# A change to a kernel

A Trainium2 kernel in Tile. Each change is traced through the code before it is run; then its result is given, and at the end why.

## The inputs

From the reference program:

~~~python
D_MODEL = 1024
BATCH = 1
SEQ = 1024
DEPTH = 1
DEC_BATCH = 8
DEC_SEQ = 4
PAST_LEN = 4096
PAGE_SIZE = 128
ATTN_WIDTH = D_MODEL // 2
HEAD_DIM = 64
N_HEADS = ATTN_WIDTH // HEAD_DIM
N_KV_HEADS = 2
GROUP = N_HEADS // N_KV_HEADS
KV_WIDTH = N_KV_HEADS * HEAD_DIM
WINDOW = 128
POOL_WIDTH = D_MODEL - ATTN_WIDTH
POOL_WINDOWS = (2, 4, 8, 16)
N_POOL_GROUPS = len(POOL_WINDOWS)
POOL_GROUP_WIDTH = POOL_WIDTH // N_POOL_GROUPS
POOL_STATE = max(POOL_WINDOWS) - 1
IN_WIDTH = ATTN_WIDTH + 2 * KV_WIDTH + POOL_WIDTH
MIX_WIDTH = ATTN_WIDTH + POOL_WIDTH
D_FF = ((8 * D_MODEL + 3 * 256 - 1) // (3 * 256)) * 256
PLE_DIM = 256
EPS = 1e-6
kernel_name = "hymba_pool_swa_sink_decoder_step"
_drawn_inputs = setup_inputs
def setup_inputs(seed: int = 0) -> dict:
    key = jax.random.key(seed)
    ks = jax.random.split(key, 24)
    f32 = jnp.float32
    def nrm(k, shape, scale):
        return jax.random.normal(k, shape, f32) * scale
    def gain(k, shape):
        return 1.0 + 0.1 * jax.random.normal(k, shape, f32)
    return {
        "x_prompt": nrm(ks[0], (BATCH, SEQ, D_MODEL), 1.0),
        "x_sample": nrm(ks[1], (DEC_BATCH, DEC_SEQ, D_MODEL), 1.0),
        "p_prompt": nrm(ks[2], (DEPTH, BATCH, SEQ, PLE_DIM), 1.0),
        "p_sample": nrm(ks[3], (DEPTH, DEC_BATCH, DEC_SEQ, PLE_DIM), 1.0),
        "cache_k": nrm(ks[4], (DEPTH, DEC_BATCH, WINDOW, N_KV_HEADS, HEAD_DIM), 1.0),
        "cache_v": nrm(ks[5], (DEPTH, DEC_BATCH, WINDOW, N_KV_HEADS, HEAD_DIM), 1.0),
        "state_pool": nrm(ks[6], (DEPTH, DEC_BATCH, POOL_STATE, POOL_WIDTH), 1.0),
        "norm_mix_pre": gain(ks[7], (DEPTH, D_MODEL)),
        "norm_mix_post": gain(ks[8], (DEPTH, D_MODEL)),
        "norm_ffn_pre": gain(ks[9], (DEPTH, D_MODEL)),
        "norm_ffn_post": gain(ks[10], (DEPTH, D_MODEL)),
        "w_in": nrm(ks[11], (DEPTH, D_MODEL, IN_WIDTH), D_MODEL ** -0.5),
        "w_out": nrm(ks[12], (DEPTH, MIX_WIDTH, D_MODEL), MIX_WIDTH ** -0.5),
        "attn_sinks": nrm(ks[13], (DEPTH, N_HEADS), 0.5),
        "w_pool": nrm(ks[14], (DEPTH, N_POOL_GROUPS, POOL_GROUP_WIDTH, POOL_GROUP_WIDTH), POOL_GROUP_WIDTH ** -0.5),
        "pool_scale": gain(ks[15], (DEPTH, POOL_WIDTH)),
        "w_gate": nrm(ks[16], (DEPTH, D_MODEL, D_FF), D_MODEL ** -0.5),
        "w_up": nrm(ks[17], (DEPTH, D_MODEL, D_FF), D_MODEL ** -0.5),
        "w_down": nrm(ks[18], (DEPTH, D_FF, D_MODEL), D_FF ** -0.5),
        "w_ple": nrm(ks[19], (DEPTH, PLE_DIM, D_MODEL), PLE_DIM ** -0.5),
        "w_ple_gate": nrm(ks[20], (DEPTH, D_MODEL, D_MODEL), D_MODEL ** -0.5),
    }
def setup_inputs(seed=0):
    import zlib
    import numpy as np
    out = dict(_drawn_inputs(seed))
    spreads = {}
    factors = {'attn_sinks': 8.0}
    for name, (base, spread) in spreads.items():
        noise = np.random.default_rng([zlib.crc32(name.encode()), seed]).standard_normal(out[name].shape)
        drawn = base * np.exp(spread * noise) if base else spread * noise
        out[name] = __import__('jax').numpy.asarray(drawn.astype(out[name].dtype))
    for name, factor in factors.items():
        out[name] = (out[name] * factor).astype(out[name].dtype)
    return out
~~~

## The kernel

This version passes the check below. Parts that the changes do not touch are left out, as marked.

~~~python
from contextlib import ExitStack
import numpy as np
import concourse.bass as bass
import concourse.tile as tile
from concourse import mybir
from concourse._compat import with_exitstack
from concourse.masks import make_identity
F32 = mybir.dt.float32
F32R = mybir.dt.float32r
AF = mybir.ActivationFunctionType
ALU = mybir.AluOpType
AX = mybir.AxisListType
P = 128
D = 1024
KC = D // P
SEQ = 1024
NDEC, DSEQ = 8, 4
T = SEQ + NDEC * DSEQ
G = 3
N = T // G
NS = (N,) * G
OFF = tuple(N * g for g in range(G + 1))
NX = N
TB = 3
WIN = 128
NB = SEQ // WIN
PW = (2, 4, 8, 16)
PST = 15
FFC = 22
SLAB = 4
NSLAB = FFC // SLAB
REST = FFC - SLAB * NSLAB
AHEAD = 3
LOOK = 4
PLE = 256
EPS = 1e-6
NEG = -1.0e30
UPRE = 16
UEXT = PST + DSEQ
ULEN = UPRE + SEQ + NDEC * UEXT
W_PAIRS = 4
W_RAW = 3
WARM = 8
A_SLOTS = 30
@with_exitstack
def trunk_kernel(
# ... lines 47 to 62 left out
    sink_d,
    masks,
    dmask,
    pfix,
# ... lines 67 to 77 left out
):
    nc = tc.nc
    te, ve, se, ge = nc.tensor, nc.vector, nc.scalar, nc.gpsimd
    cpool = ctx.enter_context(tc.tile_pool(name="cpool", bufs=1))
    wpool = ctx.enter_context(tc.tile_pool(name="wpool", bufs=1))
    apool = ctx.enter_context(tc.tile_pool(name="apool", bufs=1))
    spool = ctx.enter_context(tc.tile_pool(name="spool", bufs=2))
    psum = ctx.enter_context(tc.tile_pool(name="psum", bufs=8, space=bass.MemoryType.PSUM))
    dpool = ctx.enter_context(tc.tile_pool(name="dpool", bufs=1, space=bass.MemoryType.DRAM))
    cnt = [0]
    def nm(s):
        cnt[0] += 1
        return f"{s}{cnt[0]}"
    def act_tile(shape, dt=F32, s="a"):
        return apool.tile(shape, dt, tag="a", bufs=A_SLOTS, name=nm(s))
    def half(g, dt=F32, s="h"):
        return act_tile([P, 4, NS[g]], dt, s)
    pinned = [False]
    def mt(out, src):
        ins = te.transpose(out, src, ident)
        if pinned[0]:
            tc.keep_in_program_order(ins)
    def mm(*args, **kw):
        ins = te.matmul(*args, **kw)
        if pinned[0]:
            tc.keep_in_program_order(ins)
    def bank():
        return psum.tile([P, 512], F32, tag="b", name=nm("b"))
    def tmp(n, s="t", dt=F32):
        return spool.tile([P, n], dt, tag="tmp", bufs=6, name=nm(s), padded_shape=[P, NX])
    def const(shape, src=None, s="c", dt=F32):
        t = cpool.tile(shape, dt, name=nm(s))
        if src is not None:
            nc.scalar.dma_start(t, src)
        return t
# ... lines 113 to 123 left out
    ge.memset(ones, 1.0)
    ones_r = const([P, P], dt=F32R)
    ge.tensor_copy(ones_r, ones)
    epst = const([P, 1])
# ... lines 128 to 130 left out
    def fix(ins):
        if fixed[0]:
            tc.keep_in_program_order(ins)
    def split(hi, lo, src):
        fix(se.copy(hi, src))
        fix(ve.tensor_tensor(lo, src, hi.bitcast(F32), op=ALU.subtract))
    raws, pairs = {}, {}
    def w_load(j):
        if j >= len(plan) or j in raws:
            return
        src, shape = plan[j]
        t = wpool.tile(shape, F32, tag="wr", bufs=W_RAW, name=nm("wr"))
        nc.sync.dma_start(t, src)
        raws[j] = t
    def w_tile(shape, s):
        return wpool.tile(shape, F32R, tag="wp", bufs=2 * W_PAIRS, name=nm(s))
    def w_split(j):
        if j >= len(plan) or j in pairs:
            return
        w_load(j)
        shape = plan[j][1]
        hi, lo = w_tile(shape, "wh"), w_tile(shape, "wl")
        split(hi, lo, raws[j])
        pairs[j] = (hi, lo)
    lazy = [False]
    def weights(j, ahead=W_PAIRS - 1):
        for i in range(j, j + (0 if lazy[0] else ahead) + 1):
            w_split(i)
            w_load(i + 1)
        return pairs[j]
    def add_plan(src, shape):
        plan.append((src, shape))
        return len(plan) - 1
    U0 = [add_plan(w_in[6 + c], [P, KC, P]) for c in range(4)]
    WK = add_plan(w_in[0], [P, KC, P])
    WV = add_plan(w_in[1], [P, KC, P])
    WQ = [add_plan(w_in[2 + c], [P, KC, P]) for c in range(4)]
    WOP = [add_plan(w_out_a[1, j], [P, 4, 256]) for j in range(2)]
    WOA, WO = [[], []], [[None] * 4, [None] * 4]
# ... lines 170 to 174 left out
    ITEMS = []
    def item(kind, *js):
        ITEMS.append((kind, js))
        return len(ITEMS) - 1
    def direct_item(src, shape=(P, KC, P)):
        return item("direct", add_plan(src, list(shape)))
    def half_item(src):
        return item("half", add_plan(src, [P, KC, P]))
    def small_item(src):
        return item("small", add_plan(src, [P, 2, 256]))
    def seven_items(a1, a2, small=None):
        jg = direct_item(a1)
        more = () if small is None else (small_item(small),)
        ju = half_item(a2)
        return (jg, ju, item("sums", jg, ju), *more)
    STEPS = []
    def step(kind, *args):
        STEPS.append((kind, args))
    def s_one(s, i):
        c = SLAB * s + i
        step("one", s, i, (direct_item(w_gu[c, 0]), direct_item(w_gu[c, 1])))
    def s_pair(s, i):
        c = SLAB * s + i
        step("pair", s, i, seven_items(w_gu[c, 0], w_gu[c, 1]))
    def s_dn_one(s, *ts):
        for t in ts:
            step("dn_one", s, t, direct_item(w_dn[s, t // 2, t % 2]))
    def s_dn_pair(s, j):
        step("dn_pair", s, j, seven_items(w_dn[s, j, 0], w_dn[s, j, 1]))
    def s_dn_rest(*gs):
        step("dn_rest", gs, [direct_item(w_dl[j], (P, REST, 512)) for j in range(2)])
# ... lines 206 to 240 left out
    LATE = (6, 7, *range(6))
# ... lines 242 to 247 left out
    def two_in_one(shape):
        t = w_tile([P, 2, shape[1] * shape[2]], "w2")
        return tuple(t[:, h, :].rearrange("p (a b) -> p a b", a=shape[1]) for h in range(2))
    def need(k, ahead=LOOK):
        for i in range(len(made), min(k + ahead + 1, len(ITEMS))):
# ... lines 253 to 261 left out
            elif kind == "small":
# ... lines 263 to 265 left out
                made[i] = hl
            else:
                made[i] = w_sums(*(raws[ITEMS[j][1][0]] for j in js))
            for kind, js in ITEMS[i + 1 : i + 3]:
                if kind != "sums":
                    w_load(js[0])
        return made[k]
    def gemm(ps, ops, start=True, stop=True):
        last = len(ops) - 1
        for i, (wh, wl, xh, xl) in enumerate(ops):
            mm(ps, wh, xh, start=start and i == 0, stop=False)
            mm(ps, wh, xl, start=False, stop=False)
            mm(ps, wl, xh, start=False, stop=stop and i == last)
    def ops8(w, xs):
        wh, wl = w
        return [
            (wh[:, k, :], wl[:, k, :], xs[k // 4][0][:, k % 4, :], xs[k // 4][1][:, k % 4, :])
            for k in range(KC)
        ]
    def rstd_steps(acc):
        n = acc.shape[1]
        sm = bank()
        for i in range(TB):
            at = min(i * P, n - P)
            mm(sm[:, i : i + 1], acc[:, at : at + P], ones[:, 0:1], start=True, stop=True)
        sd = spool.tile([P, TB], F32, tag="sd", name=nm("sd"))
        fix(se.activation(sd, sm[:, :TB], AF.Sqrt, bias=epst, scale=1.0 / D))
        fix(ve.reciprocal(sd, sd))
        hl = spool.tile([P, 2, TB], F32R, tag="hl", name=nm("hl"))
# ... lines 295 to 298 left out
        for h in range(2):
            dg = dg2[:, h]
            fix(
                ve.tensor_tensor(
                    dg, diag, hl[:, h].bitcast(F32).unsqueeze(2).to_broadcast([P, TB, P]), op=ALU.mult
                )
            )
# ... lines 306 to 308 left out
        for h in range(2):
            mm(ps[:, :n], ones_r, dgs[h][:, :n], start=h == 0, stop=h == 1)
        return ps[:, :n]
    def acc_rows():
        t = act_tile([P, 4, NX], s="acc")
        return [t[:, g, : NS[g]] for g in range(G)]
    def sum_halves(sqs, acc, eng=ve):
        a, b = sqs
        fix(eng.tensor_tensor(a, a, b, op=ALU.add))
        fix(eng.tensor_tensor(a[:, 0:2, :], a[:, 0:2, :], a[:, 2:4, :], op=ALU.add))
        fix(eng.tensor_tensor(acc, a[:, 0, :], a[:, 1, :], op=ALU.add))
    def bc4(r):
        return r.unsqueeze(1).to_broadcast([P, 4, r.shape[1]])
    def load(dst, src):
        tc.keep_in_program_order(nc.sync.dma_start(dst, src))
    tc.keep_in_program_order(se.activation(const([P, 1]), epst, AF.Sqrt))
    warm = bank()
    for _ in range(WARM):
        te.matmul(warm[:, :P], ones, ones, start=True, stop=True)
    xr = {}
    def x_load(g, h, n=1):
        xr[g, h] = half(g, s="xr")
        for c in range(0, 4, 4 // n):
            cs = slice(c, c + 4 // n)
            k = slice(4 * h + c, 4 * h + c + 4 // n)
            load(xr[g, h][:, cs, :], x[:, k, OFF[g] : OFF[g + 1]])
    xs, acc1, r1 = [[None] * 2 for _ in range(G)], acc_rows(), [None] * G
    def x_operand(g, h):
        t = xr[g, h]
        hi, lo = half(g, F32R), half(g, F32R)
        for c in range(4):
            gc = gn[:, 0, 4 * h + c : 4 * h + c + 1]
            fix(se.activation(hi[:, c, :], t[:, c, :], AF.Identity, scale=gc))
            fix(
                ve.scalar_tensor_tensor(
                    lo[:, c, :], t[:, c, :], gc, hi[:, c, :].bitcast(F32), op0=ALU.mult, op1=ALU.subtract
                )
            )
        xs[g][h] = hi, lo
    def x_squares(g):
        for h in range(2):
            fix(se.activation(xr[g, h], xr[g, h], AF.Square))
    def x_sums(g):
        sum_halves([xr[g, h] for h in range(2)], acc1[g])
    def u_load(c, h):
        j = U0[c]
        if h == 0:
            shape = plan[j][1]
            raws[j] = act_tile(shape) if c == 3 else wpool.tile(shape, F32, tag="wr", bufs=W_RAW, name=nm("wr"))
        load(raws[j][:, 4 * h : 4 * h + 4, :], plan[j][0][:, 4 * h : 4 * h + 4, :])
    def u_split(c, h):
        j = U0[c]
        if h == 0:
            pairs[j] = w_tile(plan[j][1], "wh"), w_tile(plan[j][1], "wl")
        split(*(t[:, 4 * h : 4 * h + 4, :] for t in pairs[j]), raws[j][:, 4 * h : 4 * h + 4, :])
# ... lines 364 to 373 left out
    x_load(1, 1)
    fixed[0] = True
    u_split(0, 0)
    x_operand(0, 0)
# ... lines 378 to 393 left out
    wpl = wpool.tile([P, 4, P], F32, tag="wr", bufs=W_RAW, name="wpl")
    nc.sync.dma_start(wpl, w_pool)
    mixp, mixa = [None] * G, [None] * G
    def mix_tiles(g):
        return half(g, F32R, "mh"), half(g, F32R, "ml")
# ... lines 399 to 407 left out
    def toks(a, g):
        lo, hi = UPRE + OFF[g], UPRE + min(SEQ, OFF[g + 1])
        parts = [(a[:, lo:hi], slice(0, hi - lo))]
        if hi - lo < NS[g]:
            d = a[:, UPRE + SEQ : ULEN].rearrange("p (b t) -> p b t", t=UEXT)
            parts.append((d[:, :, PST:], slice(hi - lo, NS[g])))
        return parts
    def like(a, v):
        return a.rearrange("p (b t) -> p b t", t=DSEQ) if len(v.shape) == 3 else a
    us, ups = [], {}
    for c in range(4):
# ... lines 419 to 421 left out
    def u_decode(c):
        return us[c][:, UPRE + SEQ : ULEN].rearrange("p (b t) -> p b t", t=UEXT)
    def u_prod(c, g, h):
        if h == 0:
            ups[c, g] = bank()
        ps = ups[c, g][:, : NS[g]]
        wh, wl = pairs[U0[c]]
        xh, xl = xs[g][h]
        for k in range(4):
            mm(ps, wh[:, 4 * h + k, :], xh[:, k, :], start=h == 0 and k == 0, stop=False)
            mm(ps, wh[:, 4 * h + k, :], xl[:, k, :], start=False, stop=False)
        for k in range(4):
            mm(ps, wl[:, 4 * h + k, :], xh[:, k, :], start=False, stop=h == 1 and k == 3)
    def u_evict(c, g):
        for v, cols in toks(us[c], g):
            fix(ve.tensor_tensor(v, like(ups[c, g][:, cols], v), like(r1[g][:, cols], v), op=ALU.mult))
    def u_norm(steps, g):
        try:
            next(steps)
        except StopIteration as e:
            fix(se.copy(acc1[g], e.value))
            r1[g] = acc1[g]
    pinned[0] = True
    norms = [None] * G
    norms[0] = rstd_steps(acc1[0])
# ... lines 447 to 450 left out
    u_norm(norms[0], 0)
    x_sums(1)
    u_prod(1, 1, 0)
    x_operand(2, 0)
    u_norm(norms[0], 0)
    for c in range(4):
        u_evict(c, 0)
        if c >= 2:
            u_prod(c, 1, 0)
    fixed[0] = False
    x_operand(2, 1)
    for c in range(4):
        u_prod(c, 1, 1)
    norms[1] = rstd_steps(acc1[1])
    u_norm(norms[1], 1)
    for h in range(2):
        u_prod(0, 2, h)
    u_norm(norms[1], 1)
    x_squares(2)
    x_sums(2)
    for c in range(4):
        u_evict(c, 1)
        se.copy(u_decode(c)[:, :, 0:PST], stt[:, c])
    split(wplh, wpll, wpl)
    norms[2] = rstd_steps(acc1[2])
    u_norm(norms[2], 2)
    for h in range(2):
        u_prod(1, 2, h)
    u_norm(norms[2], 2)
    u_evict(0, 2)
    u_evict(1, 2)
    for c in (2, 3):
        for h in range(2):
            u_prod(c, 2, h)
        u_evict(c, 2)
    def u_pool(c):
        ue, dec = us[c], u_decode(c)
        ge.tensor_copy(ppo[:, c, :], ue[:, UPRE + SEQ - PST : UPRE + SEQ])
        ge.tensor_copy(pso[:, c], dec[:, :, DSEQ:UEXT])
        s = ue
        two = [act_tile([P, ULEN]) for _ in range(min(2, c + 1))]
        for sh in range(c + 1):
            k = 1 << sh
            s2 = two[sh % 2]
            lo = 2 * k - 1
            ge.tensor_tensor(s2[:, lo:ULEN], s[:, lo:ULEN], s[:, lo - k : ULEN - k], op=ALU.add)
            s = s2
        ge.tensor_tensor(s[:, UPRE : UPRE + 16], s[:, UPRE : UPRE + 16], pfx[:, c, :], op=ALU.mult)
        for g in range(G):
            if mixp[g] is None:
                mixp[g] = mix_tiles(g)
            hi, lo = mixp[g]
            for (sv, cols), (uv, _) in zip(toks(s, g), toks(ue, g)):
                ve.scalar_tensor_tensor(sv, sv, 1.0 / PW[c], uv, op0=ALU.mult, op1=ALU.subtract)
                split(like(hi[:, c, cols], sv), like(lo[:, c, cols], sv), sv)
    def u_mix(c):
        for g in range(G):
            ps = bank()
            hi, lo = mixp[g][0][:, c, :], mixp[g][1][:, c, :]
            gemm(ps[:, : NS[g]], [(wplh[:, c, :], wpll[:, c, :], hi, lo)])
            gc = psc[:, c : c + 1]
            se.activation(hi, ps[:, : NS[g]], AF.Identity, scale=gc)
            ve.scalar_tensor_tensor(lo, ps[:, : NS[g]], gc, hi.bitcast(F32), op0=ALU.mult, op1=ALU.subtract)
    qkv = []
    def project(i, j, g):
        ps = bank()
        gemm(ps[:, : NS[g]], ops8(weights(j), xs[g]))
        ve.tensor_tensor(qkv[i][:, OFF[g] : OFF[g + 1]], ps[:, : NS[g]], r1[g], op=ALU.mult)
    PROJ = [WK, WV, *WQ]
    for i, j in enumerate(PROJ):
        qkv.append(act_tile([P, T]))
        for g in range(G) if j != WQ[-1] else (2, 0):
            project(i, j, g)
        if i < 4:
            u_pool(i)
        if 1 <= i < 5:
            u_mix(i - 1)
    kT, vT, qT = qkv[0], qkv[1], qkv[2:]
    nc.scalar.dma_start(pp_o, ppo)
    nc.scalar.dma_start(ps_o, pso)
    misc = act_tile([P, 6, P])
    qd, am, vdec = misc[:, 0, :], misc[:, 1:5, :], misc[: NDEC * DSEQ, 5, :]
    for c in range(4):
        n = NDEC * DSEQ
        ge.tensor_copy(qd[:, c * n : (c + 1) * n], qT[c][:, SEQ:])
    ys = [[half(g, s="y"), None] for g in range(G)]
    nc.scalar.dma_start(am, masks)
    nskp, nskd = const([P, 8]), const([P, 2])
    ge.tensor_scalar(nskp, skp, -1.0, None, op0=ALU.mult)
    ge.tensor_scalar(nskd, skd, -1.0, None, op0=ALU.mult)
    vtok, vmix = act_tile([P, NB, P]), act_tile([P, NB, P])
    def v_turned():
        for h in range(2):
            ps = bank()
            for i in range(4):
                b = 4 * h + i
                mt(ps[:, i * P : (i + 1) * P], vT[:, b * P : (b + 1) * P])
            v = ps.rearrange("p (b c) -> p b c", c=P)
            se.copy(vtok[:, 4 * h : 4 * h + 4, :], v)
            ge.tensor_copy(vmix[0:64, 4 * h : 4 * h + 4, :], vtok[0:64, 4 * h : 4 * h + 4, :])
        ge.tensor_copy(vmix[64:P, 1:NB, :], vtok[64:P, 0 : NB - 1, :])
        ps = bank()
        mt(ps[: NDEC * DSEQ, :P], vT[:, SEQ:])
        se.copy(vdec, ps[: NDEC * DSEQ, :P])
        nc.scalar.dma_start(kp_o, kT[:, SEQ - WIN : SEQ])
        nc.scalar.dma_start(vp_o, vtok[:, NB - 1, :])
    def put(o, lo_tok, n):
        v = o[:, : 4 * n].rearrange("p (c t) -> p c t", t=n)
        at = lo_tok
        while at < lo_tok + n:
            g = max(i for i in range(G) if OFF[i] <= at)
            m = min(lo_tok + n, OFF[g + 1]) - at
            if mixa[g] is None:
                mixa[g] = mix_tiles(g)
            hi, lo = mixa[g]
            src = v[:, :, at - lo_tok : at - lo_tok + m]
            dst = slice(at - OFF[g], at - OFF[g] + m)
            se.copy(hi[:, :, dst], src)
            ve.tensor_tensor(lo[:, :, dst], src, hi[:, :, dst].bitcast(F32), op=ALU.subtract)
            at += m
    def softmax(*parts):
        scale = 0.125
        held = []
        for t, nh, sk, nsk in parts:
            mx = spool.tile([P, nh], F32, tag="mx", name=nm("mx"))
            fix(ve.tensor_reduce(mx, t, axis=AX.X, op=ALU.max))
            nmx = spool.tile([P, nh], F32, tag="nmx", name=nm("nmx"))
            fix(ve.scalar_tensor_tensor(nmx, mx, -scale, nsk, op0=ALU.mult, op1=ALU.min))
            es = spool.tile([P, nh], F32, tag="es", name=nm("es"))
            fix(ve.tensor_tensor(es, sk, nmx, op=ALU.add))
            held.append((nmx, es))
        sums = []
        for (t, nh, _, _), (nmx, es) in zip(parts, held):
            se.activation(es, es, AF.Exp)
            sm = spool.tile([P, nh], F32, tag="sm", name=nm("sm"))
            for c in range(nh):
                se.activation(
                    t[:, c, :], t[:, c, :], AF.Exp, bias=nmx[:, c : c + 1], scale=scale, accum_out=sm[:, c : c + 1]
                )
            sums.append(sm)
        for (t, nh, _, _), (_, es), sm in zip(parts, held, sums):
            fix(ve.tensor_tensor(sm, sm, es, op=ALU.add))
            fix(ve.reciprocal(sm, sm))
            nk = t.shape[2]
            ge.tensor_tensor(t, t, sm.unsqueeze(2).to_broadcast([P, nh, nk]), op=ALU.mult)
    def m4(i):
        return am[:, i, :].unsqueeze(1).to_broadcast([P, 4, WIN])
    def v4(a):
        return a.rearrange("p (c k) -> p c k", k=WIN)
    def scores(b, now_=True):
        t = act_tile([P, 8, WIN])
        nk = 2 * WIN if b else WIN
        lo = b * WIN + WIN - nk
        at = WIN * 4 // nk
        both = [[bank() for _ in range(4 // at)] for _ in range(2)]
        for c in range(4):
            for kv in range(2):
                rows = slice(64 * kv, 64 * kv + 64)
                i = c % at
                mm(
                    both[kv][c // at][:, i * nk : (i + 1) * nk],
                    qT[c][rows, b * WIN : (b + 1) * WIN],
                    kT[rows, lo : lo + nk],
                    start=True,
                    stop=True,
                )
        for kv in range(2):
            tk = t[:, 4 * kv : 4 * kv + 4, :]
            for i, ps in enumerate(both[kv]):
                tc_ = tk[:, i * at : (i + 1) * at, :]
                v = ps.rearrange("p (c k) -> p c k", k=nk)
                if b:
                    m = am[:, 0, :].unsqueeze(1).to_broadcast([P, at, WIN])
                    se.copy(tc_, v[:, :, :WIN])
                    ve.copy_predicated(tc_, m.bitcast(mybir.dt.int32), v[:, :, WIN:])
                else:
                    ve.tensor_tensor(tc_, v, m4(1), op=ALU.add)
        if now_:
            weigh(t)
        return t
    def weigh(t):
        for kv in range(2):
            hs = slice(4 * kv, 4 * kv + 4)
            softmax((t[:, hs, :], 4, skp[:, hs], nskp[:, hs]))
    def turned(b, t):
        ptc = act_tile([P, 8, WIN])
        ptp = act_tile([P, 8, WIN]) if b else None
        for kv in range(2):
            ps = bank()
            hs = slice(4 * kv, 4 * kv + 4)
            for c in range(4):
                mt(ps[:, c * P : (c + 1) * P], t[:, 4 * kv + c, :])
            fix(ve.tensor_tensor(ptc[:, hs, :], v4(ps), m4(2), op=ALU.mult))
            if b:
                fix(ve.tensor_tensor(ptp[:, hs, :], v4(ps), m4(3), op=ALU.mult))
        return ptc, ptp
    def values(b, parts):
        ptc, ptp = parts
        sides = [(kv, slice(64 * kv, 64 * kv + 64), slice(4 * kv, 4 * kv + 4)) for kv in range(2)]
        if not b:
            o = bank()
            for kv, cols, hs in sides:
                mm(o[cols, :], vtok[:, b, cols], ptc[:, hs, :], start=True, stop=True)
            put(o, 0, WIN)
            return
        q = [slice(0, 64), slice(64, P)]
        os_ = [bank() for _ in range(2)]
        for i, v in enumerate((vmix, vtok)):
            for kv, cols, hs in sides:
                mm(os_[i][cols, :256], v[:, b, cols], ptc[:, hs, q[i]], start=True, stop=False)
        for i in range(2):
            for kv, cols, hs in sides:
                mm(os_[i][cols, :256], vtok[q[i], b - 1, cols], ptp[q[i], hs, q[i]], start=False, stop=True)
        for i in range(2):
            put(os_[i], b * WIN + 64 * i, 64)
    ckt = act_tile([P, NDEC, WIN])
    cvt = act_tile([P, NDEC, P])
    dmt = act_tile([P, NDEC * WIN + NDEC * DSEQ])
    nc.sync.dma_start(ckt, ck)
    nc.sync.dma_start(cvt, cv)
    nc.sync.dma_start(dmt, dmask)
    NK = NDEC * WIN + NDEC * DSEQ
    def dscores():
        ts = [act_tile([P, 1, NK]) for _ in range(2)]
        for lo, n in ((0, 512), (512, 512), (1024, NDEC * DSEQ)):
            for kv in range(2):
                rows = slice(64 * kv, 64 * kv + 64)
                ps = bank()
                if lo < 1024:
                    k = ckt[rows].rearrange("p b w -> p (b w)")[:, lo : lo + n]
                else:
                    k = kT[rows, SEQ:]
                mm(ps[:, :n], qd[rows], k, start=True, stop=True)
                ve.tensor_tensor(ts[kv][:, 0, lo : lo + n], ps[:, :n], dmt[:, lo : lo + n], op=ALU.add)
        softmax(*((ts[kv], 1, skd[:, kv : kv + 1], nskd[:, kv : kv + 1]) for kv in range(2)))
        return ts
    def dturned(t):
        pt = act_tile([P, NDEC + 1, P])
        for lo in (0, 4, 8):
            ps = bank()
            n = min(4, NDEC + 1 - lo)
            if lo < 8:
                for i in range(n):
                    mt(ps[:, i * P : (i + 1) * P], t[:, 0, (lo + i) * P : (lo + i + 1) * P])
                se.copy(pt[:, lo : lo + n, :], ps.rearrange("p (b c) -> p b c", c=P))
            else:
                mt(ps[: NDEC * DSEQ, :P], t[:, 0, 1024:])
                se.copy(pt[: NDEC * DSEQ, 8, :], ps[: NDEC * DSEQ, :P])
        return pt
    def dvalues(pts, o):
        sides = [slice(64 * kv, 64 * kv + 64) for kv in range(2)]
        def own(a, b):
            return a.rearrange("p (h r) -> p h r", h=4)[:, :, DSEQ * b : DSEQ * (b + 1)]
        for pt, cols in zip(pts, sides):
            mm(o[cols, :P], vdec[:, cols], pt[: NDEC * DSEQ, 8, :], start=True, stop=False)
        for b in range(NDEC):
            for pt, cols in zip(pts, sides):
                mm(own(o[cols, :P], b), cvt[:, b, cols], own(pt[:, b, :], b), start=False, stop=b == NDEC - 1)
    def out_pool(m, g):
        wh, wl = weights(WOP[m // 2], 1)
        cols = slice((m % 2) * P, (m % 2 + 1) * P)
        ps = bank()
        hi, lo = mixp[g]
        gemm(ps[:, : NS[g]], [(wh[:, k, cols], wl[:, k, cols], hi[:, k, :], lo[:, k, :]) for k in range(4)])
        se.copy(ys[g][0][:, m, :], ps[:, : NS[g]])
    acc = acc_rows()
    def squares_into(acc_g, src, first, eng=ve):
        if first:
            se.activation(acc_g, src, AF.Square)
        else:
            sq = tmp(src.shape[-1], "sq")
            se.activation(sq, src, AF.Square)
            eng.tensor_tensor(acc_g, acc_g, sq, op=ALU.add)
    def out_attn(m, g):
        wh, wl = weights(WOA[g != 2][m // 2], 1)
        cols = slice((m % 2) * P, (m % 2 + 1) * P)
        ps = bank()
        hi, lo = mixa[g]
        gemm(ps[:, : NS[g]], [(wh[:, k, cols], wl[:, k, cols], hi[:, k, :], lo[:, k, :]) for k in range(4)])
        yv = ys[g][0][:, m, :]
        ve.tensor_tensor(yv, yv, ps[:, : NS[g]], op=ALU.add)
        squares_into(acc[g], yv, m == 0)
        se.activation(yv, yv, AF.Identity, scale=gn[:, 1, m : m + 1])
    def out_proj(m, g):
        w = weights(WO[g != 2][m], int(g == 2 and m < KC - 1))
        ps = bank()
        if ys[g][1] is None:
            ys[g][1] = half(g, s="y")
        gemm(ps[:, : NS[g]], ops8(w, [mixa[g], mixp[g]]))
        se.activation(ys[g][1][:, m - 4, :], ps[:, : NS[g]], AF.Identity, scale=gn[:, 1, m : m + 1])
        squares_into(acc[g], ps[:, : NS[g]], False)
    pool = [(out_pool, m, g) for h in (0, 2) for g in (2, 0, 1) for m in (h, h + 1)]
    fill = pool[:9]
    for i in range(4):
        fill += [(out_attn, i, 2), (out_proj, 4 + i, 2)]
    fill += pool[9:]
    def filler(n):
        for _ in range(n):
            if fill:
                f, *at = fill.pop(0)
                f(*at)
    order = [6, 7, 5, 0, 1, 2, 3, 4]
    v_turned()
    fixed[0] = True
    td = dscores()
    fixed[0] = False
    t = scores(order[0], False)
    project(5, WQ[-1], 1)
    filler(1)
    od = bank()
    pts = [dturned(td[0])]
    filler(1)
    pts.append(dturned(td[1]))
    weigh(t)
    filler(1)
    ahead = scores(order[1])
    dvalues(pts, od)
    put(od, SEQ, NDEC * DSEQ)
    kse = act_tile([P, NDEC, WIN])
    ge.tensor_copy(kse[:, :, : WIN - DSEQ], ckt[:, :, DSEQ:])
    ge.tensor_copy(kse[:, :, WIN - DSEQ :], kT[:, SEQ:].rearrange("p (b t) -> p b t", t=DSEQ))
    nc.scalar.dma_start(ks_o, kse)
    nc.scalar.dma_start(vs_o, cvt[DSEQ:, :, :])
    nc.scalar.dma_start(vn_o, vdec)
    for a, b in zip(order, order[1:] + [None]):
        fixed[0] = lazy[0] = b is None
        t2 = ahead or (None if b is None else scores(b))
        ahead = None
        filler(1)
        parts = turned(a, t)
# ... lines 781 to 793 left out
    x1d = [[dpool.tile([P, 4, NS[g]], F32, name=nm("x1d")) for _ in range(2)] for g in range(G)]
# ... lines 795 to 798 left out
    def turn(n):
        now[0] += n
        for ch in [ch for ch in chains if ch[2]] or list(chains):
            while ch in chains and ch[1] <= now[0]:
                try:
                    load, wait = next(ch[0])
                except StopIteration:
                    chains.remove(ch)
                    break
                dve[0] = max(dve[0], now[0]) + load / share[0]
                ch[1] = dve[0] + wait
    def chain(steps, wait=0, alone=False):
        chains.append([steps, now[0] + wait, alone])
    def finish(ch_list):
        for ch in ch_list:
            for _ in ch[0]:
                pass
            chains.remove(ch)
    def ffn_steps(g):
        r = yield from rstd_steps(acc[g])
        for yh, xh in zip(ys[g], x1[g]):
            ve.tensor_tensor(yh, yh, bc4(r), op=ALU.mult)
            ve.tensor_tensor(xh, xh, yh, op=ALU.add)
            se.activation(yh, xh, AF.Square)
            yield 20, 0
        yield 0, 13
# ... lines 825 to 827 left out
        for h in range(2):
# ... lines 829 to 835 left out
            if (g, h) == (1, 0):
                t_sum("T1", f7, ys[0], ys[1], flat(ys))
                yield 20, 0
            else:
                op = f_operand(ys[g][h], g)
                yield 10, 0
                if g == 2:
                    nc.sync.dma_start(fsd[h], ys[g][h])
                    fs[2].append(op)
                else:
                    f7[f"B{h + 1}{g + 1}"] = op
        if g == 1:
# ... lines 848 to 850 left out
    def flat(t):
        return t[0][0], t[0][1], t[1][0], t[1][1]
    def f_operand(src, g):
        hi, lo = half(g, F32R, "fh"), half(g, F32R, "fl")
        split(hi, lo, src)
        return hi, lo
    f7 = {}
    fsd = [dpool.tile([P, 4, N], F32, name=nm("fsd")) for _ in range(2)]
    def t_sum(name, b7, c0, c1, to):
        (b11, b21), (b12, b22) = c0, c1
        o11, o21, o12, o22 = to
        out, a, b = {
            "T1": (o11, b12, b11),
            "T3": (o12, b22, b12),
            "T2": (o22, b22, o11),
            "T4": (o21, b21, o22),
        }[name]
        ve.tensor_tensor(out, a, b, op=ALU.subtract)
        b7[name] = f_operand(out, 0)
    pinned[0] = True
    chain(ffn_steps(2), 8, alone=True)
    for m in range(4):
        for g in (0, 1):
# ... lines 874 to 902 left out
    def ops4(w, x):
        return [(w[0][:, k, :], w[1][:, k, :], x[0][:, k, :], x[1][:, k, :]) for k in range(4)]
    def quarter(w, h):
        return tuple(t[:, 4 * h : 4 * h + 4, :] for t in w)
    def product(w, x):
        ps = bank()
        gemm(ps[:, :N], ops4(w, x))
        turn(12)
        return ps[:, :N]
    def direct(w, xs2):
        ps = bank()
        gemm(ps[:, :N], ops8(w, xs2))
        turn(24)
        return ps[:, :N]
    def add(out, a, ps):
        ve.tensor_tensor(out, a, ps, op=ALU.add)
    def seven(items, x7, done):
        ig, iu, is_ = items[:3]
        wg = need(ig)
        p1 = tmp(N, "p1")
        se.copy(p1, product(quarter(wg, 0), x7["B11"]))
        c11 = tmp(N, "c11")
        add(c11, p1, product(quarter(wg, 1), x7["B21"]))
# ... lines 926 to 944 left out
    def hid_put(g, s, i, ht):
        if (g, s) not in hid:
            if s < NSLAB:
                hid[g, s] = half(g, F32R, "hid"), half(g, F32R, "hid")
            else:
                t = half(g, F32R, "hid")
                hid[g, s] = t[:, :REST, :], t[:, REST : 2 * REST, :]
        hi, lo = hid[g, s]
        split(hi[:, i, :], lo[:, i, :], ht)
    def h_operand(name, src):
        t = act_tile([P, 2, 2, N], F32R, "hp")
        split(t[:, 0], t[:, 1], src)
        h7[name] = t[:, 0], t[:, 1]
    def h_sum(name, out, a, b):
        ve.tensor_tensor(out, a, b, op=ALU.subtract)
        h_operand(name, out)
# ... lines 961 to 973 left out
    def do_pair(s, i, items):
        t = {}
        def done(which, c):
            t[which] = c
            if which in ("C11", "C12"):
                se.activation(c, c, AF.Silu)
            if which == "C21" and i == 0:
                finish(list(chains))
                for g in (0, 1) if s < NSLAB else ():
                    hidf[g] = half(g, s="hf")
            for g, a, b in ((0, "C21", "C11"), (1, "C22", "C12")):
                if which == ("C21", "C12")[g]:
                    if s < NSLAB:
                        ve.tensor_tensor(hidf[g][:, i, :], t[a], t[b], op=ALU.mult)
                    else:
                        ve.tensor_tensor(t[a], t[a], t[b], op=ALU.mult)
                        hid_put(g, s, i, t[a])
# ... lines 991 to 993 left out
    def do_one(s, i, items):
        if (s, i) == (AHEAD, 0):
            do_reload_sums()
        sl = tmp(N, "sl")
        se.activation(sl, direct(need(items[0]), fs[2]), AF.Silu)
        ve.tensor_tensor(sl, sl, direct(need(items[1]), fs[2]), op=ALU.mult)
        hid_put(2, s, i, sl)
    def o_add(g, m, ps):
        if os_[g] is None:
            os_[g] = [half(g, s="o") for h in range(2)]
        o = os_[g][m // 4][:, m % 4, :]
        if (g, m) not in begun:
            begun.add((g, m))
            se.copy(o, ps)
        else:
            ve.tensor_tensor(o, o, ps, op=ALU.add)
        return o
    begun = set()
    def do_dn_one(s, t, it):
        wh, wl = need(it)
        hi, lo = hid[2, s]
        for r in range(2):
            ps = bank()
            gemm(ps[:, :N], [(wh[:, 2 * c + r, :], wl[:, 2 * c + r, :], hi[:, c, :], lo[:, c, :]) for c in range(SLAB)])
            turn(12)
            o_add(2, 4 * (t % 2) + 2 * (t // 2) + r, ps[:, :N])
    accp = {}
    def do_dn_pair(s, j, items):
        ia, ib, is_ = items
        for at, which, h, x in (
            (1, ia, 0, "B11"),
            (2, ia, 1, "B21"),
# ... lines 1026 to 1030 left out
        ):
            w = need(which)
            w = w if h is None else w[h] if which == is_ else quarter(w, h)
            xh, xl = h7[x]
            if at not in accp:
                accp[at] = half(0, s="ap")
            for r in range(2):
                ps = bank()
                gemm(ps[:, :N], [(w[0][:, 2 * c + r, :], w[1][:, 2 * c + r, :], xh[:, c, :], xl[:, c, :]) for c in range(2)])
                turn(6)
                o = accp[at][:, 2 * j + r, :]
                if s:
                    ve.tensor_tensor(o, o, ps[:, :N], op=ALU.add)
                else:
                    se.copy(o, ps[:, :N])
    def do_combine():
        finish(list(chains))
        fixed[0] = False
        for a, b in ((2, 1), (1, 6), (7, 1), (1, 5), (1, 3), (4, 7), (7, 5)):
            ve.tensor_tensor(accp[a], accp[a], accp[b], op=ALU.add)
        os_[0] = [accp[2], accp[4]]
        os_[1] = [accp[1], accp[7]]
        for g in (0, 1):
            begun.update((g, m) for m in range(KC))
    osd = [dpool.tile([P, 4, N], F32, name=nm("osd")) for _ in range(2)]
    def do_spill():
        finish(list(chains))
        share[0] = 0.9
    def do_spill_sums():
        for d, t in zip(osd, os_[2]):
            nc.sync.dma_start(d, t)
    def do_reload():
        fixed[0] = True
        def steps():
            ts = [half(2, s="fr") for h in range(2)]
            for h in range(2):
                nc.sync.dma_start(ts[h], fsd[h])
            yield 0, 75
            for h in range(2):
                fs[2][h] = f_operand(ts[h], 2)
                yield 10, 12
        chain(steps())
    def do_reload_sums():
        os_[2] = [half(2, s="o") for _ in range(2)]
        for d, t in zip(osd, os_[2]):
            nc.sync.dma_start(t, d)
    x2 = [[None] * 2 for _ in range(G)]
    x2s = [None] * G
    x27 = {}
    pls = [None] * G
    x2d = [[dpool.tile([P, 4, NS[g]], F32, name=nm("x2d")) for _ in range(2)] for g in range(2)]
    acc3 = []
    def do_dn_rest(gs, its):
        if not acc3:
            acc3.extend(acc_rows())
        for g in gs:
            hi, lo = hid[g, NSLAB]
            for m in range(KC):
                wh, wl = need(its[m // 4], 1)
                cols = slice((m % 4) * P, (m % 4 + 1) * P)
                ps = bank()
                gemm(ps[:, :N], [(wh[:, c, cols], wl[:, c, cols], hi[:, c, :], lo[:, c, :]) for c in range(REST)])
                turn(6)
                squares_into(acc3[g], o_add(g, m, ps[:, :N]), m == 0)
        if 2 in gs:
            chain(one_steps(), 40)
        else:
            share[0] = 0.5
            chain(pair_steps(), 19)
    def x2_steps(g, operand):
        for h in range(2):
            x2[g][h] = half(g, s="x2")
            nc.sync.dma_start(x2[g][h], x1d[g][h])
        r = yield from rstd_steps(acc3[g])
        for h in range(2):
            yh, xh = os_[g][h], x2[g][h]
            ve.tensor_tensor(yh, yh, bc4(r), op=ALU.mult)
            for c in range(4):
                k = 4 * h + c
                ve.scalar_tensor_tensor(
                    xh[:, c, :], yh[:, c, :], gn[:, 3, k : k + 1], xh[:, c, :], op0=ALU.mult, op1=ALU.add
                )
                if c % 2:
                    yield 12, 0
            operand(g, h, xh)
            yield 10, 0
    def pl_load(g):
        pl = half(g, F32R, "pl")
        pls[g] = pl[:, 0:2, :], pl[:, 2:4, :]
        raw = act_tile([P, 2, NS[g]])
        nc.sync.dma_start(raw, p[:, :, OFF[g] : OFF[g + 1]])
        split(*pls[g], raw)
    def pair_operand(g, h, xh):
        nc.sync.dma_start(x2d[g][h], xh)
        if (g, h) != (1, 0):
            x27[f"B{h + 1}{g + 1}"] = f_operand(xh, g)
    def pair_steps():
        for g in (0, 1):
            pl_load(g)
        for g in (0, 1):
            yield from x2_steps(g, pair_operand)
        for name in ("T1", "T2", "T4", "T3"):
            t_sum(name, x27, x2[0], x2[1], flat(os_))
            yield 15, 10
    def one_steps():
        x2s[2] = []
        yield from x2_steps(2, lambda g, h, xh: x2s[2].append(f_operand(xh, g)))
        pl_load(2)
        yield 6, 0
    def embed(wp, xm, m, g, sg):
        wh, wl = need(wp)
        ph, pl = pls[g]
        cols = slice((m % 2) * P, (m % 2 + 1) * P)
        pp = bank()
        gemm(pp[:, :N], [(wh[:, k, cols], wl[:, k, cols], ph[:, k, :], pl[:, k, :]) for k in range(2)])
        turn(6)
        ve.tensor_tensor(sg, sg, pp[:, :N], op=ALU.mult)
        yo = tmp(N, "yo")
        ve.tensor_tensor(yo, sg, xm, op=ALU.add)
        nc.sync.dma_start(y_o[:, m, OFF[g] : OFF[g + 1]], yo)
    xm = [None] * 2
    def do_ple_pair(i, items):
        if i % 2 == 0:
            for g in (0, 1):
                xm[g] = half(g, s="xm")
                nc.sync.dma_start(xm[g], x2d[g][i // 2])
        def done(which, c):
            r, g = (int(a) - 1 for a in which[1:])
            m = 2 * i + r
            se.activation(c, c, AF.Sigmoid)
            embed(items[3], xm[g][:, m % 4, :], m, g, c)
        seven(items, x27, done)
    def do_ple_one(m, wp, w):
        if m == LATE[0]:
            finish(list(chains))
        sg = tmp(N, "sg")
        se.activation(sg, direct(need(w), x2s[2]), AF.Sigmoid)
        embed(wp, x2[2][m // 4][:, m % 4, :], m, 2, sg)
    do = {
        "one": do_one,
        "pair": do_pair,
        "dn_one": do_dn_one,
        "dn_pair": do_dn_pair,
        "dn_rest": do_dn_rest,
        "combine": do_combine,
        "spill": do_spill,
        "spill_sums": do_spill_sums,
        "reload": do_reload,
        "ple_pair": do_ple_pair,
        "ple_one": do_ple_one,
    }
    for kind, args in STEPS:
        if kind == "ple_pair" and args[0] == 0:
            finish(list(chains))
            share[0] = 0.5
        do[kind](*args)
_OUTS = [
    ("y", (P, KC, T)),
    ("kp", (P, WIN)),
    ("vp", (P, P)),
    ("pp", (P, 4, PST)),
    ("ks", (P, NDEC, WIN)),
    ("vs", (WIN - DSEQ, NDEC, P)),
    ("vn", (NDEC * DSEQ, P)),
    ("ps", (P, 4, NDEC, PST)),
]
def _layout(i):
    f = lambda a: np.asarray(a, dtype=np.float32) if not isinstance(a, np.ndarray) else a
    i = {k: f(v) for k, v in i.items()}
    tok = lambda a, s, c: np.concatenate([a.reshape(-1, c), s.reshape(-1, c)]).reshape(T, c // P, P).transpose(2, 1, 0)
    heads = np.concatenate([np.r_[64 * c : 64 * c + 64, 64 * (4 + c) : 64 * (4 + c) + 64] for c in range(4)])
    w_in = i["w_in"][0]
    w_in = w_in[:, np.r_[512:768, heads, 768:1280]]
    w_out = i["w_out"][0][np.r_[heads, 512:1024]]
    tiles = lambda w: w.reshape(w.shape[0] // P, P, w.shape[1] // P, P).transpose(2, 1, 0, 3)
    wd = i["w_down"][0]
    gains = np.stack([i[n][0].reshape(KC, P).T for n in ("norm_mix_pre", "norm_mix_post", "norm_ffn_pre", "norm_ffn_post")], 1)
    sinks = i["attn_sinks"][0]
    q, c = np.arange(WIN)[:, None], np.arange(WIN)[None, :]
    masks = np.stack([1.0 * (c <= q), np.where(c <= q, 0.0, NEG), 1.0 * ((q <= c) | ((q >= 64) & (c < 64))), 1.0 * (q > c)], 1)
    r = np.arange(P)[:, None]
    rb, rj = (r % 32) // DSEQ, r % DSEQ
    kb, kw = np.arange(NDEC * WIN)[None, :] // WIN, np.arange(NDEC * WIN)[None, :] % WIN
    nb, nj = np.arange(NDEC * DSEQ)[None, :] // DSEQ, np.arange(NDEC * DSEQ)[None, :] % DSEQ
    dmask = np.concatenate([(rb == kb) & (kw > rj), (rb == nb) & (nj <= rj)], 1)
    pfix = np.stack([np.maximum(w / (np.arange(16) + 1.0), 1.0) for w in PW])
    out = {
        "x": tok(i["x_prompt"], i["x_sample"], D),
        "p": tok(i["p_prompt"], i["p_sample"], PLE),
        "w_in": tiles(w_in),
        "w_out_a": w_out[:, :512].reshape(2, 4, P, 2, 256).transpose(0, 3, 2, 1, 4),
        "w_out_b": tiles(w_out[:, 512:]),
        "w_pool": i["w_pool"][0].transpose(1, 0, 2),
        "w_gu": np.stack([tiles(i["w_gate"][0]), tiles(i["w_up"][0])], 1),
        "w_dn": wd[: SLAB * NSLAB * P].reshape(NSLAB, SLAB, P, 2, 2, 2, P).transpose(0, 4, 3, 2, 1, 5, 6).reshape(NSLAB, 2, 2, P, KC, P),
        "w_dl": wd[SLAB * NSLAB * P :].reshape(REST, P, 2, 512).transpose(2, 1, 0, 3),
        "w_pg": tiles(i["w_ple_gate"][0]),
        "w_ple": i["w_ple"][0].reshape(2, P, 4, 256).transpose(2, 1, 0, 3),
        "gains": gains,
        "pscale": i["pool_scale"][0].reshape(4, P).T,
        "sink_p": np.broadcast_to(sinks, (P, 8)),
        "sink_d": np.repeat(sinks.reshape(2, 4).T, 32, axis=0),
        "masks": masks.astype(np.float32),
        "dmask": np.where(dmask, 0.0, NEG).astype(np.float32),
        "pfix": np.broadcast_to(pfix, (P, 4, 16)).astype(np.float32),
        "ck": i["cache_k"][0].reshape(NDEC, WIN, P).transpose(2, 0, 1),
        "cv": i["cache_v"][0].reshape(NDEC, WIN, P).transpose(1, 0, 2),
        "st": i["state_pool"][0].reshape(NDEC, PST, 4, P).transpose(3, 2, 0, 1),
    }
    return {k: np.ascontiguousarray(v) for k, v in out.items()}
def kernel(**inputs):
    import concourse.bacc as _bacc
    from concourse.bass_utils import run_bass_kernel_spmd as _run
    nc = _bacc.Bacc("TRN2", target_bir_lowering=False, num_devices=1, dynamic_dma_scratch_size=1024)
    arrays, args = {}, []
    for name, a in _layout(inputs).items():
        arrays[f"in_{name}_dram"] = a
        args.append(nc.dram_tensor(f"in_{name}_dram", a.shape, mybir.dt.from_np(a.dtype), kind="ExternalInput").ap())
    for name, shape in _OUTS:
        args.append(nc.dram_tensor(f"out_{name}_dram", shape, F32, kind="ExternalOutput").ap())
    with tile.TileContext(nc) as tc:
        trunk_kernel(tc, *args)
    r = _run(nc, [arrays], core_ids=[0])
    o = {name: np.asarray(r.results[0][f"out_{name}_dram"]) for name, _ in _OUTS}
    y = o["y"].transpose(2, 1, 0).reshape(T, D)
    kv = lambda a: a.reshape(1, -1, WIN, 2, 64)
    return (
        y[:SEQ].reshape(1, SEQ, D),
        y[SEQ:].reshape(NDEC, DSEQ, D),
        kv(o["kp"].T),
        kv(o["vp"]),
        o["pp"].transpose(2, 1, 0).reshape(1, 1, PST, 512),
        kv(o["ks"].transpose(1, 2, 0)),
        kv(np.concatenate([o["vs"].transpose(1, 0, 2), o["vn"].reshape(NDEC, DSEQ, P)], 1)),
        o["ps"].transpose(2, 3, 1, 0).reshape(1, NDEC, PST, 512),
    )
~~~

## The check

Each version is built for the chip and then run in the instruction-level simulator with its race detector on. The run must end, and the outputs must be finite and agree with the reference within bounds. A version can fail by a data race, a semaphore race, a deadlock, NaN or inf, wrong values, a read of memory that it has not written, or a refusal by the build. The simulator fills memory that was never written with NaN and refuses most reads of bytes that still belong to an earlier tile. Tile gives a tile its slot at its first write; tiles of one tag take their slots in the order in which the code first writes them, while other ready work may be reordered; a deadlock over slots is found when the kernel is built.

## Change 1, to the kernel above

~~~diff
--- before.py
+++ after.py
@@ -603,26 +603,29 @@
         lo = b * WIN + WIN - nk
         at = WIN * 4 // nk
         both = [[bank() for _ in range(4 // at)] for _ in range(2)]
+        sides = [(0, WIN, 0, 0, nk)] if not b else [(0, 64, 64, 0, 192), (64, WIN, 0, 64, 192)]
         for c in range(4):
-            for kv in range(2):
-                rows = slice(64 * kv, 64 * kv + 64)
-                i = c % at
-                mm(
-                    both[kv][c // at][:, i * nk : (i + 1) * nk],
-                    qT[c][rows, b * WIN : (b + 1) * WIN],
-                    kT[rows, lo : lo + nk],
-                    start=True,
-                    stop=True,
-                )
+            i = c % at
+            for q0, q1, at0, k0, n in sides:
+                for kv in range(2):
+                    rows = slice(64 * kv, 64 * kv + 64)
+                    mm(
+                        both[kv][c // at][q0:q1, i * nk + at0 : i * nk + at0 + n],
+                        qT[c][rows, b * WIN + q0 : b * WIN + q1],
+                        kT[rows, lo + k0 : lo + k0 + n],
+                        start=True,
+                        stop=True,
+                    )
         for kv in range(2):
             tk = t[:, 4 * kv : 4 * kv + 4, :]
             for i, ps in enumerate(both[kv]):
                 tc_ = tk[:, i * at : (i + 1) * at, :]
                 v = ps.rearrange("p (c k) -> p c k", k=nk)
                 if b:
-                    m = am[:, 0, :].unsqueeze(1).to_broadcast([P, at, WIN])
-                    se.copy(tc_, v[:, :, :WIN])
-                    ve.copy_predicated(tc_, m.bitcast(mybir.dt.int32), v[:, :, WIN:])
+                    se.copy(tc_, v[:, :, 64:192])
+                    for rs, ks, at0 in ((slice(0, 64), slice(0, 64), 192), (slice(64, P), slice(64, P), 0)):
+                        m = am[rs, 0, ks].unsqueeze(1).to_broadcast([64, at, 64])
+                        ve.copy_predicated(tc_[rs, :, ks], m.bitcast(mybir.dt.int32), v[rs, :, at0 : at0 + 64])
                 else:
                     ve.tensor_tensor(tc_, v, m4(1), op=ALU.add)
         if now_:
@@ -1207,7 +1210,7 @@
     gains = np.stack([i[n][0].reshape(KC, P).T for n in ("norm_mix_pre", "norm_mix_post", "norm_ffn_pre", "norm_ffn_post")], 1)
     sinks = i["attn_sinks"][0]
     q, c = np.arange(WIN)[:, None], np.arange(WIN)[None, :]
-    masks = np.stack([1.0 * (c <= q), np.where(c <= q, 0.0, NEG), 1.0 * ((q <= c) | ((q >= 64) & (c < 64))), 1.0 * (q > c)], 1)
+    masks = np.stack([1.0 * np.where(q < 64, c <= q, c > q), np.where(c <= q, 0.0, NEG), 1.0 * ((q <= c) | ((q >= 64) & (c < 64))), 1.0 * (q > c)], 1)
     r = np.arange(P)[:, None]
     rb, rj = (r % 32) // DSEQ, r % DSEQ
     kb, kw = np.arange(NDEC * WIN)[None, :] // WIN, np.arange(NDEC * WIN)[None, :] % WIN
~~~

### Trace

1. The hunks.
- Hunk 1a, `scores`: a new list `sides` splits each score matmul for b > 0 into two matmuls of 64 query rows and 192 keys. It touches the PSUM tiles `both[kv][..]` (tag "b"), `qT[c]` and `kT`. The loop order becomes c, side, kv.
- Hunk 1b, eviction for b > 0: `se.copy` now reads `v[:, :, 64:192]`, and two 64-partition `copy_predicated` calls replace one. It touches `t` (tag "a"), `am[:, 0, :]` and the same banks.
- Hunk 2, `_layout`: mask 0 becomes `c <= q` for q < 64 and `c > q` for q >= 64. The shape is unchanged.

2. Case b = 0. Here nk = 128, lo = 0, at = 4, with one bank per kv. `sides = [(0, WIN, 0, 0, nk)]` gives the output `[0:128, i*128 : i*128+128]`, queries 0:128 and keys 0:128. These are the old operands in the old order (c outer, kv inner). The eviction `ve.tensor_tensor(tc_, v, m4(1), op=ALU.add)` is untouched and uses mask 1. Block 0 behaves as before.

3. Case b > 0, writes. nk = 256, lo = (b-1)*128, at = 2, two banks per kv, four in all as before. Key index k runs from lo: 0..127 is the previous block, 128..255 the current block.
- Side A (0, 64, 64, 0, 192): partitions 0:64, columns i*256+64 to i*256+256, keys 0..191. Column j holds key j-64.
- Side B (64, 128, 0, 64, 192): partitions 64:128, columns i*256 to i*256+192, keys 64..255. Column j holds key j+64.

For i = 1 side A ends at column 512, the width of the `[P, 512]` bank, and side B ends at 448. First call b = 6: lo = 640, A reads `kT` 640:832, B reads 704:896. For b = 7: lo = 768, B reads 832:1024 and queries 960:1024, inside T = 1056. For b = 1: lo = 0, A reads 0:192. All accesses are in bounds.

4. Are unwritten PSUM bytes read? Per head slot, rows 0:64 lack columns 0..63 and rows 64:128 lack columns 192..255.
- `se.copy(tc_, v[:, :, 64:192])` covers all 128 rows. Side A wrote 64..255 and side B wrote 0..191, so both cover 64..191.
- First `copy_predicated`: `v[0:64, :, 192:256]`, written by side A.
- Second: `v[64:128, :, 0:64]`, written by side B.

Both holes are avoided, for both i, since c = 0..3 fills `c // at` in {0, 1} and `c % at` in {0, 1}. `tc_` is fully written by the copy before the predicated writes.

5. Values. The old code left in `t[q, c]` the current key c where c <= q, else the previous key c. New code, four quarters:
- q < 64, the copy: position p takes column 64+p, key p, so the previous block's key p for all 128 positions. For p >= 64 > q that is the wanted value.
- q < 64, p < 64: the predicated source is column 192+p, key 128+p, the current key p, taken where `c <= q`. Matches.
- q >= 64, the copy: column 64+p is key 128+p, the current key p. For p < 64 <= q that is wanted.
- q >= 64, p in 64..127: source column p-64 is key p, the previous key p, taken where `c > q`. The mask slice `am[64:P, 0, 64:P]` holds `c > q` at absolute q, c. Matches.

Test q = 70: p = 70 keeps column 134, key 198 = current 70. p = 71 takes column 7, key 71 = previous 71. Test q = 3: p = 3 takes column 195, key 131 = current 3, and p = 4 keeps previous 4. The tile `t` equals the old one, so `turned` and `values` see the same layout.

6. Other users of mask 0. `m4` is called with 1, 2 and 3 in the printed lines, and those masks are unchanged. `np.where(q < 64, c <= q, c > q)` broadcasts to [128, 128]. `am` is loaded by `nc.scalar.dma_start(am, masks)` before any call of `scores`. The bitcast of 1.0 is nonzero and of 0.0 is zero.

7. Written-bits. Every score matmul has `start=True, stop=True`, so it overwrites its own output. The Trainium skill, "PSUM — Partial Sum Buffer", states that a first matmul clears bits and not data, over the bank on the quadrants it writes. Side A covers quadrants 0-1 and side B quadrants 2-3. Head i = 1 clears the bits of head i = 0, but nothing accumulates there and its data remain readable.

8. Do two TensorE writes collide in a bank? The contraction rows are `slice(64*kv, 64*kv+64)`, so kv picks the row tile and the output's start partition (0 or 64) picks the column tile. The PSUM page allows different column tiles in one bank on disjoint partitions, and forbids different row tiles in one bank at once. Bank `both[kv][..]` receives only rows of that kv. Sequence for c = 0: A/kv0 to `both[0][0]`, A/kv1 to `both[1][0]`, B/kv0 to `both[0][0]`, B/kv1 to `both[1][0]`. A and B in one bank share the row tile and differ in column tile. The two row tiles land in separate live tiles, hence separate banks. No forbidden pair arises.

9. Matmul legality. The stationary operand is 64 x 64, the moving one 64 x 192, both starting at partition 64*kv. The output starts at 0 or 64. The Trainium skill, "TensorE: Matmul & The Clock Gate", requires the tile position to match these start partitions at 0/32/64/96: positions (0,0), (64,0), (0,64), (64,64) all qualify. Each output stays within one bank, with 192 <= 512 columns, contiguous fp32.

10. `copy_predicated` legality. Output `[64, 2, 64]`, mask `[64, 2, 64]` and source `[64, 2, 64]` agree. All three use `rs`, so they start at the same partition, 0 or 64. One tensor input is in PSUM, which respects the limit of one. The mask is the SBUF input, and the output starts in its quadrant, so no pair of SBUF inputs in different quadrants appears. The write goes to SBUF in a 4-byte type.

11. Ordering. ScalarE's copy and VectorE's predicated copies read the same bank and write overlapping bytes of `tc_`. The write-after-write on `tc_[rs, :, ks]` makes Tile place each predicated copy behind the ScalarE copy, which also separates the bank reads. The two predicated copies touch disjoint partitions on one engine. All readers wait on the matmuls into their bank through Tile's dependency tracking. No manual semaphore is added or removed.

12. Slots. No tile is added. First writes to the banks come in the order `both[0][0]`, `both[1][0]`, `both[0][1]`, `both[1][1]`, identical to the old order. Each bank is released after its last predicated copy. SBUF use is unchanged, and no new slot cycle forms.

13. Weighing. No unwritten read, wrong value, bank conflict or illegal operand was found. The riskiest new access is the full-height PSUM read over a bank written in two staggered halves; `v[:, :, 64:192]` closes it, being the intersection of A's 64..255 and B's 0..191. The residual risks are a read check coarser than the bytes addressed and a builder refusal of the 64 x 64 tiles. The version should pass.

Verdict before the run: it passes the check (chance of passing: 88 in 100).

### Result

The version passed the check. It also gave the right result on a Trainium2 chip.

## Why change 1 passed

A near version read memory that it had not written, or went out of bounds:

~~~text
RuntimeError: Attempt to read data for psum tensor b184_1367 (id: 58) accessed memory that's potentially conflicting with
  - b165_1309 (line 105, id: 50)
~~~

From that version to this one:

~~~diff
--- before.py
+++ after.py
@@ -604,14 +604,14 @@
         at = WIN * 4 // nk
         both = [[bank() for _ in range(4 // at)] for _ in range(2)]
-        sides = [(0, WIN, 0, nk)] if not b else [(0, 64, 0, 3 * 64), (64, WIN, 64, nk)]
+        sides = [(0, WIN, 0, 0, nk)] if not b else [(0, 64, 64, 0, 192), (64, WIN, 0, 64, 192)]
         for c in range(4):
             i = c % at
-            for q0, q1, k0, k1 in sides:
+            for q0, q1, at0, k0, n in sides:
                 for kv in range(2):
                     rows = slice(64 * kv, 64 * kv + 64)
                     mm(
-                        both[kv][c // at][q0:q1, i * nk + k0 : i * nk + k1],
+                        both[kv][c // at][q0:q1, i * nk + at0 : i * nk + at0 + n],
                         qT[c][rows, b * WIN + q0 : b * WIN + q1],
-                        kT[rows, lo + k0 : lo + k1],
+                        kT[rows, lo + k0 : lo + k0 + n],
                         start=True,
                         stop=True,
@@ -623,7 +623,8 @@
                 v = ps.rearrange("p (c k) -> p c k", k=nk)
                 if b:
-                    m = am[:, 0, :].unsqueeze(1).to_broadcast([P, at, WIN])
-                    se.copy(tc_, v[:, :, :WIN])
-                    ve.copy_predicated(tc_, m.bitcast(mybir.dt.int32), v[:, :, WIN:])
+                    se.copy(tc_, v[:, :, 64:192])
+                    for rs, ks, at0 in ((slice(0, 64), slice(0, 64), 192), (slice(64, P), slice(64, P), 0)):
+                        m = am[rs, 0, ks].unsqueeze(1).to_broadcast([64, at, 64])
+                        ve.copy_predicated(tc_[rs, :, ks], m.bitcast(mybir.dt.int32), v[rs, :, at0 : at0 + 64])
                 else:
                     ve.tensor_tensor(tc_, v, m4(1), op=ALU.add)
@@ -1210,5 +1211,5 @@
     sinks = i["attn_sinks"][0]
     q, c = np.arange(WIN)[:, None], np.arange(WIN)[None, :]
-    masks = np.stack([1.0 * (c <= q), np.where(c <= q, 0.0, NEG), 1.0 * ((q <= c) | ((q >= 64) & (c < 64))), 1.0 * (q > c)], 1)
+    masks = np.stack([1.0 * np.where(q < 64, c <= q, c > q), np.where(c <= q, 0.0, NEG), 1.0 * ((q <= c) | ((q >= 64) & (c < 64))), 1.0 * (q > c)], 1)
     r = np.arange(P)[:, None]
     rb, rj = (r % 32) // DSEQ, r % DSEQ
~~~

For b > 0 each 256-column head slot is now written in two halves, so it has holes. With `(0, 64, 64, 0, 192)` rows 0:64 fill columns 64..255. With `(64, WIN, 0, 64, 192)` rows 64:128 fill columns 0..191. The full-height `se.copy(tc_, v[:, :, 64:192])` reads exactly the intersection. The predicated reads, `v[0:64, :, 192:256]` and `v[64:128, :, 0:64]`, each stay in their own half's written columns.

The near version wrote columns 0..191 for rows 0:64 and 64..255 for rows 64:128, but kept the old eviction. `se.copy(tc_, v[:, :, :WIN])` read columns 0..63 of rows 64:128, and `v[:, :, WIN:]` read columns 192..255 of rows 0:64; no matmul wrote either. The message names a read of `b184_1367` conflicting with the earlier tile `b165_1309`. It names no instruction; the copy is likely the one, as it comes first. In the original kernel those two lines were safe because one matmul wrote all 128 rows and 256 columns.

The rule is the check's, and the message shows a case of it: most reads of bytes still belonging to an earlier tile are refused. Under `c <= q` the near version would likely overwrite or discard those bytes on a chip (not run).

The trace in hindsight. The forecast was right. Step 4 decided it: it listed the two holes per head slot and tested all three PSUM reads against them, the fault the near version met. Step 5 closed the values. Step 6 counted users of `am` in printed lines only; step 11 rested on Tile's dependency tracking. The result settles both doubts of step 13: the build accepted the 64 x 64 stationary operands, and the read check did not refuse banks with unread holes. The chip run gave the right result for steps 7 and 8.

To carry over. When matmuls are narrowed so that they write only part of a PSUM tile, list the written rows and columns and test each evicting read against them, including reads whose data a predicate later discards. The simulator refuses most reads of bytes that still belong to an earlier tile.
